# A change to a kernel

A Trainium2 kernel in raw Bass. Each change is traced through the code before it is run; then its result is given, and at the end why.

## The inputs

From the reference program:

~~~python
D_MODEL = 1024
BATCH = 1
SEQ = 256
DEPTH = 1
MEM_LEN = 256
EPS = 1e-6
M_HEADS = 4
M_DV = D_MODEL // 8
M_DQK = M_DV // 2
M_CONV = 4
M_CHUNK = 64
A_HEADS = 8
A_KV_HEADS = 2
A_DH = 64
WINDOW = 128
A_BLOCK = 128
X_HEADS = 4
X_DH = D_MODEL // X_HEADS
P_HEADS = 8
P_NKEYS = 128
P_EXPERTS = P_NKEYS * P_NKEYS
P_KEY_DIM = 128
P_TOPK = 16
P_TOKEN_BLOCK = 128
IN_SIZES = (M_HEADS * M_DQK, M_HEADS * M_DQK, M_HEADS * M_DV, M_HEADS * M_DV, M_HEADS, M_HEADS,
            A_HEADS * A_DH, A_KV_HEADS * A_DH, A_KV_HEADS * A_DH)
P_IN = sum(IN_SIZES)
MIX_WIDTH = M_HEADS * M_DV + A_HEADS * A_DH
DEPTH_2 = 2
SB_HEADS = 8
SB_HEAD_DIM = 64
SB_WIDTH = SB_HEADS * SB_HEAD_DIM
RET_HEADS = 4
RET_HEAD_DIM = 128
RET_WIDTH = RET_HEADS * RET_HEAD_DIM
EVEN_IN = 3 * SB_WIDTH + 4 * RET_WIDTH
GLA_HEADS = 4
GLA_DK = 128
GLA_DV = 256
GLA_K_WIDTH = GLA_HEADS * GLA_DK
GLA_V_WIDTH = GLA_HEADS * GLA_DV
GLA_GATE_RANK = 16
GLA_GATE_TAU = 16.0
D_FF = 2816
CONV_WIDTH = 3
def setup_inputs(seed=0):
    out = dict(first_inputs(seed))
    for name, value in second_inputs(seed + 1).items():
        if name != "x":
            out[name + "_2"] = value
    return out
def setup_inputs(seed=0):
    import zlib
    import numpy as np
    out = dict(_drawn_inputs(seed))
    spreads = {}
    factors = {'conv_b': 3.36,
     'b_igate': 64.0,
     'g_mhead': 4.32,
     'sinks': 2.995,
     'g_cross': 8.0,
     'g_mem': 8.0,
     'g_ffn': 31.894,
     'sb_q_gain_2': 8.0,
     'sb_k_gain_2': 8.0,
     'ret_out_gain_2': 4.913,
     'gla_b_alpha_2': 3.21,
     'gla_out_gain_2': 20.23,
     'ffn_conv_b_2': 8.0,
     'ffn_norm_g_2': 3.973}
    for name, (base, spread) in spreads.items():
        noise = np.random.default_rng([zlib.crc32(name.encode()), seed]).standard_normal(out[name].shape)
        drawn = base * np.exp(spread * noise) if base else spread * noise
        out[name] = __import__('jax').numpy.asarray(drawn.astype(out[name].dtype))
    for name, factor in factors.items():
        out[name] = (out[name] * factor).astype(out[name].dtype)
    return out
~~~

## The kernel

This version passes the check below. Parts that the changes do not touch are left out, as marked.

~~~python
from contextlib import ExitStack
import numpy as np
import concourse.bass as bass
from concourse import mybir
F32 = mybir.dt.float32
F32R = mybir.dt.float32r
U32 = mybir.dt.uint32
I32 = mybir.dt.int32
ALU = mybir.AluOpType
ACT = mybir.ActivationFunctionType
AX = mybir.AxisListType.X
P = 128
D = 1024
T = 256
TB = T // P
# ... lines 16 to 22 left out
NEG = -3.0e38
MASKED = -1.0e30
PAIRS = 64
UNITS = 2 * P
UNIT = KD * P
RAW_U = 4
HIGH_U = 3
LOW_U = 2
# ... lines 31 to 33 left out
WEIGHTS = [("in", 10), ("xk", 4), ("xv_a", 1), ("out", 4), ("xv_b", 1), ("xq", 4), ("xv_c", 2), ("xo", 4), ("pq", 8),
           ("even", 14), ("even_out", 4), ("up0", 22), ("down0", 11),
           ("odd", 13), ("odd_out", 4), ("up1", 22), ("down1", 11)]
SLOT_OF = {}
# ... lines 38 to 40 left out
BEFORE = SLOT_OF["even"]
# ... lines 42 to 53 left out
    _c += _n
N_ROWS = _c
CONST = {}
_c = 0
for _name, _n in [("ident", 128), ("ones", 128), ("iota", 128)]:
    CONST[_name] = (_c, _n)
    _c += _n
N_KEPT = _c
for _name, _n in [("causal", 128), ("strict", 128), ("negstrict", 128),
                  ("negones", 128), ("band", 256), ("sel", 512), ("cos", 128), ("sin", 128), ("decay", 1024),
                  ("tri64", 128), ("blk64", 128), ("half", 2)]:
    CONST[_name] = (_c, _n)
    _c += _n
N_CONST = _c
def residual_turns(stage, n, first, begun=0):
    return [(stage, 2 - begun), (f"norm{n}", 1), (stage, 1), (f"norm{n}", 1), (stage, 1), (f"norm{n}", 1), (first, 1), (f"norm{n}", 1)]
SPREAD_AT = (20, 41)
# ... lines 71 to 85 stand in the diff
    for q in range(PAIRS):
        out += [("sel", 1)] * (q in SPREAD_AT) + [("A", 1)] + [("keys", 4)] * (q == 0)
        out += [("G", len(groups_of(q)))] if groups_of(q) else []
    return out + [("peer", 4)]
TURNS = ([("norm0", 4), ("w_qk", 2), ("spread0", 1), ("w_gk", 1), ("w_aq", 2), ("w_av", 1), ("wscore", 6), ("w_v", 1), ("mcols", 1),
          ("mrow", 2), ("norm1", 4), ("w_v", 1), ("w_o", 1), ("mscore", 4), ("w_o", 1), ("spread1", 1), ("xk", 1), ("mout", 4),
# ... lines 92 to 98 stand in the diff
         + [("up0", 1), ("spread5", 1), ("up0", 20), ("res3", 4), ("norm6", 2), ("ga", 1), ("norm6", 2), ("odd", 2), ("spread6", 1),
            ("gx", 2), ("odd", 2), ("cum", 4), ("dec", 1), ("odd", 2), ("glaT", 4)]
         + 4 * [("gscore", 2), ("gstate", 2), ("odd", 1), ("gout", 2)] + [("odd", 2), ("gT", 2), ("res4", 1), ("gT", 2)]
         + residual_turns("res4", 7, "up1", 1)
         + [("up1", 1), ("spread7", 1), ("up1", 20), ("res5", 4)])
EVEN = [0, 1, 3, 4, 5, 6, 2]
PIECES = [1, 1, 4, 4, 1, 4, 2, 4]
SPREADS = [0, 1, 3, 5, 6, 7]
BEHIND = [0, 2, 3, 4, 5, 6, 7]
TURN_OF = {}
_seen = {}
for _name, _n in TURNS:
    for _i in range(_n):
        _c = len(TURN_OF)
        TURN_OF[_name, _seen.get(_name, 0)] = (_c % 8, _c // 8)
        _seen[_name] = _seen.get(_name, 0) + 1
class Steps:
# ... lines 116 to 122 left out
def program(nc, t):
    with ExitStack() as ctx:
# ... lines 125 to 151 left out
        RAW_AT = keep.at
# ... lines 153 to 214 left out
        v16 = p3("v16", 16, 16)
        i16 = p3("i16", 16, 16, dt=U32)
        i16f = p3("i16f", 16, 16)
        onehot = p3("onehot", 8, 16, 16)
        cand = p3("cand", 8, 256)
# ... lines 220 to 222 left out
        posf = p3("posf", 2, 8, 16)
# ... lines 224 to 228 left out
        raw_u = Area(RAW_AT)("raw_u", RAW_U, UNIT)
        aside = Area(RAW_AT + RAW_U * UNIT)
# ... lines 231 to 237 left out
        assert first_pair.at <= HIGH_AT
        units = Area(HIGH_AT)
        hi_u = units("hi_u", HIGH_U, UNIT, dt=F32R)
        lo_u = units("lo_u", LOW_U, UNIT, dt=F32R)
        OH_AT = units.at
        oh2 = units("oh2", 2, GROUP, P)
        oh1 = units("oh1", 2, GROUP, P)
        a_in = Area(OH_AT)("a_in", 4, 2 * T)
        spread_g = units("spread_g", TB, P, P)
        assert units.at == WORDS
        crossing = Area(XH)
        chi = crossing("chi", 2, 2, T, dt=F32R)
        clo = crossing("clo", 2, 2, T, dt=F32R)
        g_final = crossing("g_final", D)
        lo_up = crossing("lo_up", UNIT, dt=F32R)
        def pair_halves(q):
            return (chi0[:, :, :], clo0[:, :, :]) if q == 0 else (chi[:, q % 2, :, :], clo[:, q % 2, :, :])
# ... lines 255 to 261 stand in the diff
        ARENA2 = block2.at
        e4 = Area(ARENA2)
        ev = [None] * 7
        for i in (0, 1, 3, 4, 2, 5, 6):
            ev[i] = e4(f"ev{i}", TB, 512)
        sbW = Area(ARENA2)("sbW", 8, 384)
        sq4 = e4("sq4", TB, D)
        rot = e4("rot", TB, 8, P)
        sbqT = e4("sbqT", 4, T)
        sbkT = e4("sbkT", 4, T)
        rqT = e4("rqT", 4, T)
        rkT = e4("rkT", 4, T)
        sbA = e4("sbA", 4, 384)
        sbB = e4("sbB", 4, 384)
        sbL = e4("sbL", 4, 384)
        sbR = sbA
# ... lines 278 to 312 left out
        weights_used = sem("weights_used")
        params = sem("params_loaded")
        mem_loaded = sem("mem_loaded")
        S = sem
# ... lines 317 to 320 left out
        def _(sp):
            def weights(n):
                if RAW <= n < BEFORE or n >= BEFORE + RAW:
# ... lines 324 to 334 left out
            for n in range(3, BEFORE):
                weights(n)
            for u in range(UNITS):
                if u == UNITS - 4:
                    for i in range(2):
                        sp.wait_ge(S(f"aside{i}"), 16 * (PAIRS // 2))
                    sp.wait_ge(S("unit_used"), P + 2)
                    weights(BEFORE)
                if u < RAW_U:
                    sp.wait_ge(S("weights_split"), BEFORE - 2 + u // 2 + 1)
                else:
                    sp.wait_ge(S("unit_split"), u - RAW_U + 1)
                sp.dma_start(raw_u[:, u % RAW_U, :], t["experts"][u]).then_inc(S(f"unit_loaded{u % RAW_U}"), 16)
            for n in range(BEFORE + 1, N_SLOTS):
                if n < BEFORE + RAW:
                    sp.wait_ge(S("unit_split"), UNITS - RAW_U + 2 * (n - BEFORE))
# ... lines 351 to 359 left out
        def _(pool):
            pool.wait_ge(S("cross_done"), 1)
            pool.dma_start(keysT[:, :, :], t["keysT"]).then_inc(S("keys_loaded"), 16)
            def second_hots(g):
# ... lines 364 to 366 left out
                for j in range(GROUP):
                    at = GROUP * g + j
                    pool.tensor_scalar(oh2[:, g % 2, j, :], cst("iota"), sel_T[:, 1, at:at + 1], None, ALU.is_equal)                        .then_inc(S("oh2_made"), 1)
# ... lines 370 to 376 left out
            for q in range(PAIRS):
# ... lines 378 to 381 left out
                if q == 3:
                    b, u = TURN_OF["A", PAIRS - 1]
# ... lines 384 to 389 left out
            def scaled_ffn(layer):
                pool.wait_ge(S("spread_made"), 1 + layer)
                def u_part(m):
                    s_ = m % 2
# ... lines 394 to 398 left out
                    pool.tensor_tensor(upad[:, s_, 2:T + 2], u_raw[:, s_, :], spread[:, :], ALU.mult).then_inc(S("u_scaled"), 1)
# ... lines 400 to 412 left out
        def _(pe):
# ... lines 414 to 422 left out
            def drained(stage, *which):
                for i in which:
# ... lines 425 to 430 left out
            def freeing(ins):
                if cur.pop("free", False):
                    ins.then_inc(weights_used, 1)
# ... lines 434 to 447 left out
            def three(out, lhs, rhs, first, last, skip=False):
                freeing(pe.matmul(out, lhs[0], rhs[0], start=first, stop=False, skip_group_check=skip))
                pe.matmul(out, lhs[0], rhs[1], start=False, stop=False, skip_group_check=skip)
                return pe.matmul(out, lhs[1], rhs[0], start=False, stop=last, skip_group_check=skip)
# ... lines 452 to 611 left out
            def residual(stage, name, n, first, slot_of, outs, ready={}, between=None, opening=None):
# ... lines 613 to 626 left out
                of = cur["b"]
# ... lines 628 to 633 left out
                cur["b"] = of
# ... lines 635 to 666 left out
                        a = hd * T + dc * P
                        mm = pe.matmul(bank[:, dc * T:(dc + 1) * T], vx[:, kb, a:a + P], xT[:, hd, kb, :],
                                       start=(kb == 0), stop=(kb == 1))
                close(mm)
            residual("res1", "xo", 3, "pq", ("pq", 0), outs_T, ready={2 * hd: [("xout", hd)] for hd in range(4)})
            pe.wait_ge(S("keys_loaded"), 16)
            def key_products(tb, part):
                drained("pq", *range(4 * part, 4 * part + 4))
                for g in (2 * part, 2 * part + 1):
                    bank = open_("keys", 4 * part + 2 * tb + g % 2)
                    for c in range(4):
                        lst = 4 * g + c
                        mm = pe.matmul(bank[:, c * P:(c + 1) * P], pqT[:, lst, tb * P:(tb + 1) * P],
                                       keysT[:, lst % 2, :], start=True, stop=True)
                    close(mm)
            for part in range(2):
                for i in range(max(1, 4 * part), 4 * part + 4):
# ... lines 684 to 692 stand in the diff
            def unit_done(ins, u):
                if 0 < u < UNITS - 1:
                    ins.then_inc(S("unit_used"), 1)
                else:
                    freeing(ins)
            def down_unit(u, out):
                w = unit(u)
                for k in range(KD):
                    if u == 0 and k % 2 == 0:
                        pe.wait_ge(S("xn_split"), k // 2 + 1)
                    kp = slice(k * P, (k + 1) * P)
                    mm = pe.matmul(out, w[0][:, kp], xh[:, k, :], start=(k == 0), stop=False)
                    if k == 0:
                        unit_done(mm, u)
                    pe.matmul(out, w[0][:, kp], xl[:, k, :], start=False, stop=False)
                    mm = pe.matmul(out, w[1][:, kp], xh[:, k, :], start=False, stop=(k == KD - 1))
# ... lines 709 to 716 left out
            for q in range(PAIRS):
                if q in SPREAD_AT:
# ... lines 719 to 721 left out
                    for i, src in enumerate((ef[:, tb, 0, :, :], ef[:, tb, 1, :, :], gate[:, tb, :])):
# ... lines 723 to 726 left out
                of = cur["b"]
                down_unit(2 * q, bank[:, 0:T])
                if q == 0:
                    for tb in range(TB):
                        key_products(tb, 1)
# ... lines 732 to 734 left out
                cur["b"] = of
# ... lines 736 to 738 left out
            banks, of = [], []
            for i in range(4):
                banks.append(open_("peer", i))
                of.append(cur["b"])
            def up_half(c, w, half, tb):
# ... lines 744 to 750 left out
                if c == P - 1:
                    cur["b"] = of[2 * half + tb]
# ... lines 753 to 764 left out
            last = [unit(P + P - 2)]
            for half in range(2):
                for j in range(2):
                    if half == 0 and j == 1:
                        last.append(unit(P + P - 1))
                    for tb in range(TB):
# ... lines 771 to 774 left out
                        mm = up_half(P - 2 + j, last[j], half, tb)
# ... lines 776 to 849 left out
            for i in range(14):
# ... lines 851 to 854 left out
                elif i == 6:
                    stick_scores(0)
                elif i == 9:
# ... lines 858 to 860 left out
                elif i == 11:
# ... lines 862 to 874 left out
            def ffn(layer, res):
# ... lines 876 to 879 left out
                banks, of = [], []
                for i in range(4):
                    banks.append(open_(res, i))
                    of.append(cur["b"])
                for i in range(11):
                    w = slot(f"down{layer}", i, D, 2)
                    pe.wait_ge(S("ffn_gated"), 22 * layer + 2 * i + 2)
                    for half in range(2):
                        for tb in range(TB):
# ... lines 889 to 896 left out
                            if i == 10:
                                cur["b"] = of[2 * half + tb]
# ... lines 899 to 910 left out
            of = cur["b"]
# ... lines 912 to 921 left out
            cur["b"] = of
            close(mm)
            free_slot()
            def odd(i, between=None):
                w = slot("odd", 1 + i)
                bank = open_("odd", i)
                of = cur["b"]
# ... lines 929 to 932 left out
                cur["b"] = of
                close(mm)
                free_slot()
            def scaled_heads():
                for tb in range(TB):
                    for q, src in enumerate((qg, kg)):
# ... lines 939 to 952 left out
            for tb in range(TB):
                for q, m in enumerate(("tri64", "blk64")):
# ... lines 955 to 1001 left out
            def first_of_res4():
                w = slot("odd_out", 0)
                bank = open_("res4", 0)
                of = cur["b"]
# ... lines 1006 to 1018 left out
                cur["b"] = of
# ... lines 1020 to 1026 left out
        def _(act):
            a = Steps(act, S("scalar_done"))
            A = nc.scalar.activation
            def full(stage, i):
                bank, b, u = turn(stage, i)
                act.wait_ge(bank_full[b], u + 1)
                return bank
# ... lines 1034 to 1037 left out
            def drained(stage, *which):
                for i in which:
# ... lines 1040 to 1049 left out
            def split_hi(n):
                act.wait_ge(loaded[n % RAW], 16 * (n // RAW + 1))
                if n >= HIGH:
                    act.wait_ge(weights_used, n - HIGH + 1)
                a(A(whi[:, n % HIGH, :], raw[:, n % RAW, :], ACT.Copy), S("weights_hi"))
            def point(m):
                if m + 2 < N_SLOTS and not BEFORE <= m + 2 < BEFORE + 2:
                    split_hi(m + 2)
            def norm_hi(n, i):
                bank = full(f"norm{n}", i)
                for c in range(2):
                    k = 2 * i + c
                    a(A(normed[n][0][:, k, :], bank[:, c * T:(c + 1) * T], ACT.Copy, scale=gain(n, k)),
# ... lines 1063 to 1071 left out
            def mix_hi(stage, i, c, tok):
                bank = full(stage, i)
                a(A(xh[:, c:c + (2 if tok is None else 4), slice(0, T) if tok is None else slice(tok * P, (tok + 1) * P)],
                    bank[:, :].rearrange("p (c t) -> p c t", c=2 if tok is None else 4), ACT.Copy), S("high_made"))
            act.wait_ge(S("mlstm_ones"), 1)
            a(A(xs[:, 0:1], mv[:, 0, 0, P:P + 1], ACT.Copy))
            act.wait_ge(params, 16)
            for i in range(4):
# ... lines 1080 to 1083 left out
                a(A(whi[:, 0, place], raw[:, 0, place], ACT.Copy), S("weights_hi") if i == 3 else S("first_high"))
# ... lines 1085 to 1105 left out
            by_token(lambda tb: av[:, tb, :], full("w_av", 0), ACT.Copy, "w_av", 0, P)
            split_hi(8)
            def values(i):
                bank = full("w_v", i)
                by_token(lambda tb: mv[:, tb, 2 * i:2 * i + 2, 0:P], bank, ACT.Copy, "w_v", i)
# ... lines 1111 to 1130 left out
            def output_gates(i):
                bank = full("w_o", i)
                by_token(lambda tb: mo[:, tb, i * T:(i + 1) * T], bank, ACT.Copy, "w_o", i)
# ... lines 1134 to 1140 left out
            for hd in range(4):
                bank = full("mout", hd)
                drain(A(mnum[:, hd, :, :], bank[:, 0:2 * (P + 1)].rearrange("p (b d) -> p b d", b=2), ACT.Copy), "mout", hd)
            split_hi(13)
            for hd in range(8):
                bank = full("wT", hd)
                drain(A(wT[:, hd, :], bank[:, 0:384], ACT.Copy), "wT", hd)
# ... lines 1148 to 1156 left out
            def memory_values(i):
                bank = full("xv", i)
                by_token(lambda tb: vx[:, tb, i * T:(i + 1) * T], bank, ACT.Copy, "xv", i, r=mem_root)
# ... lines 1160 to 1184 left out
            for i in range(4):
                point(SLOT_OF["xq"] + i)
                bank = full("xq", i)
                drain(A(xqT[:, 2 * i:2 * i + 2, :], bank[:, :].rearrange("p (c t) -> p c t", c=2), ACT.Copy), "xq", i)
# ... lines 1189 to 1195 left out
                                bias=small[:, 208 + j:209 + j], accum_out=small[:, 216 + j:217 + j])
                        if c == 0:
                            a(ins)
                    drain(ins, "xscore", 2 * g + tb)
            for i in range(2):
                point(SLOT_OF["xv_c"] + i)
                memory_values(2 + i)
            for hd in range(4):
                bank = full("xT", hd)
                drain(A(xT[:, hd, :, :], bank[:, :].rearrange("p (k t) -> p k t", k=2), ACT.Copy), "xT", hd)
            for hd in range(4):
                mix_hi("xout", hd, 2 * hd, None)
            residual("res1", "xo", 3)
            act.wait_ge(S("cross_done"), 1)
            def keys_out(k):
                part, tb, g = k // 4, k // 2 % 2, 2 * (k // 4) + k % 2
# ... lines 1212 to 1241 stand in the diff
                act.wait_ge(S("coef_made"), q + 1)
                if q >= 3:
                    act.wait_ge(S("unit_used"), P + 2 * (q - 2) + 2)
                a(A(by_block(pair_halves(q)[0]), spread_g[:, :, 2 * q:2 * q + 2, :], ACT.Copy), S("coef_high"))
            for q in range(PAIRS):
                for k in range(2):
                    if q + k:
                        unit_hi(2 * q + 2 + k)
                    if q == PAIRS - 1 and k == 0:
                        coef_high(0)
                if q in GATE_AT:
                    part = GATE_AT.index(q)
                    act.wait_ge(S("gate_diff"), part + 1)
                    x = gate[:, part // 2, HALF * (part % 2):HALF * (part % 2 + 1)]
                    a(A(x, x, ACT.Exp), S("gate_exp"))
                if q in SPREAD_AT:
                    tb = SPREAD_AT.index(q)
                    bank = full("sel", tb)
                    drain(A(sel_T[:, :, tb * P:(tb + 1) * P], bank[:, 0:3 * P].rearrange("p (c t) -> p c t", c=3), ACT.Copy),
# ... lines 1261 to 1270 left out
            for q in range(PAIRS):
                for k in range(2):
                    if 2 * q + 2 + k < P:
                        unit_hi(P + 2 * q + 2 + k)
                    if k == 0 and q + 1 < PAIRS:
                        coef_high(q + 1)
                    if k == 0 and q + 2 == PAIRS:
                        split_hi(BEFORE)
            def even(n):
                split_hi(BEFORE + n)
            def even_out(i):
                bank = full("even", i)
                dst = ev[EVEN[i // 2]]
                by_token(lambda tb: dst[:, tb, (i % 2) * T:(i % 2 + 1) * T], bank, ACT.Silu if i in (10, 11) else ACT.Copy, "even", i)
# ... lines 1285 to 1311 left out
            for k in range(4):
                bank = full("sbT", k)
                dst = (sbqT, sbkT)[k % 2][:, :, (k // 2) * P:(k // 2 + 1) * P]
                drain(A(dst, bank[:, :].rearrange("p (c t) -> p c t", c=4), ACT.Copy, scale=small[:, 240 + k % 2:241 + k % 2]),
# ... lines 1316 to 1335 left out
            for k in range(4):
                bank = full("retT", k)
                dst = (rqT, rkT)[k % 2][:, :, (k // 2) * P:(k // 2 + 1) * P]
                drain(A(dst, bank[:, :].rearrange("p (c t) -> p c t", c=4), ACT.Copy), "retT", k)
# ... lines 1340 to 1357 left out
            def ffn(layer):
                up = f"up{layer}"
                point(SLOT_OF[up])
                for m in range(22):
# ... lines 1362 to 1365 left out
                    a(A(u_raw[:, s, :], bank[:, 0:T], ACT.Copy), S("u_copied"))
# ... lines 1367 to 1371 left out
                    if m:
                        drained(up, m - 1)
                        a(A(gh[:, m - 1, :], gated[:, (m - 1) % 2, :], ACT.Copy), S("gated_high"))
                drained(up, 21)
                a(A(gh[:, 21, :], gated[:, 1, :], ACT.Copy), S("gated_high"))
# ... lines 1377 to 1392 left out
            def odd_drain(i):
                bank = full("odd", i)
                by_token(lambda tb: ov[i // 2][:, tb, (i % 2) * T:(i % 2 + 1) * T], bank, ACT.Silu if i >= 8 else ACT.Copy, "odd", i)
# ... lines 1396 to 1407 left out
            for tb in range(TB):
                bank = full("cum", 2 * tb)
                a(A(lb[:, tb, :], bank[:, :], ACT.Copy))
# ... lines 1411 to 1421 left out
            for tb in range(TB):
                for q in range(2):
                    bank = full("glaT", 2 * tb + q)
                    dst = (qgT, kgT)[q][:, :, tb * P:(tb + 1) * P]
                    drain(A(dst, bank[:, :].rearrange("p (c t) -> p c t", c=4), ACT.Copy), "glaT", 2 * tb + q)
            odd_hi(7)
            for hd in range(4):
                odd_drain(5 + hd)
                odd_hi(8 + hd)
                for tb in range(TB):
                    bank = full("gout", 2 * hd + tb)
                    drain(A(og[:, tb, hd * T:(hd + 1) * T], bank[:, 0:T], ACT.Copy), "gout", 2 * hd + tb)
# ... lines 1434 to 1447 left out
        def _(dve):
            v = Steps(dve, S("vector_done"))
            V = nc.vector
            def full(stage, i):
                bank, b, u = turn(stage, i)
                dve.wait_ge(bank_full[b], u + 1)
                return bank
# ... lines 1455 to 1458 left out
            def drained(stage, *which):
                for i in which:
# ... lines 1461 to 1464 left out
            def inv_root(n):
                dve.wait_ge(S("squares"), TB * sum(PIECES[:n + 1]))
                ss = small[:, 0:8].rearrange("p (b i) -> p b i", b=TB)[:, :, 0:PIECES[n]]
                v(V.tensor_reduce(small[:, 8:10], ss, AX, ALU.add))
                v(V.tensor_scalar(small[:, 8:10], small[:, 8:10], 1.0 / D, EPS, ALU.mult, ALU.add), S("means"))
# ... lines 1470 to 1492 left out
            def by_spread(dst, bank, stage, i, r=spread):
                drain(V.tensor_tensor(dst, bank[:, :].rearrange("p (c t) -> p c t", c=2),
                                      r[:, :].unsqueeze(1).to_broadcast([P, 2, T]), ALU.mult), stage, i)
            def split_lo(n):
                dve.wait_ge(S("weights_hi"), n + 1)
                if n >= LOW:
                    dve.wait_ge(weights_used, n - LOW + 1)
                v(V.tensor_tensor(wlo[:, n % LOW, :], raw[:, n % RAW, :], whi[:, n % HIGH, :].bitcast(F32), ALU.subtract),
                  S("weights_split"))
            def point(m):
                if m + 1 < N_SLOTS and m + 1 != BEFORE:
                    split_lo(m + 1)
# ... lines 1505 to 1514 left out
            def add_residual(stage, name, n, between=None):
                for i in range(4):
# ... lines 1517 to 1519 left out
                    drain(V.tensor_tensor(piece, bank[:, :].rearrange("p (b n) -> p b n", b=2), piece, ALU.add), stage, i)
# ... lines 1521 to 1525 left out
            def add_ffn(stage):
                for half in range(2):
                    for tb in range(TB):
                        bank = full(stage, 2 * half + tb)
                        piece = h[:, tb, half * 512:(half + 1) * 512]
                        drain(V.tensor_tensor(piece, bank[:, :], piece, ALU.add), stage, 2 * half + tb)
# ... lines 1532 to 1545 left out
            split_lo(1)
            inv_root(0)
            split_lo(2)
            split_lo(3)
# ... lines 1550 to 1553 left out
            def conv(c):
                for j in range(4):
                    src, w = qkpad[:, c, j:j + T], col("conv_w", 4 * c + j)
                    if j == 0:
                        v(V.tensor_scalar(qkT[:, c, :], src, w, col("conv_b", c), ALU.mult, ALU.add))
                    else:
                        v(V.scalar_tensor_tensor(out=qkT[:, c, :], in0=src, scalar=w, in1=qkT[:, c, :],
                                                 op0=ALU.mult, op1=ALU.add), S("conv_sum") if j == 3 else None)
            conv(0)
            split_lo(4)
# ... lines 1564 to 1566 left out
            v(V.tensor_scalar(gates[0:4, 3, :], gates[0:4, 3, :], col("b_f")[0:4, :], None, ALU.add))
# ... lines 1568 to 1570 left out
            v(V.tensor_scalar(gates[0:4, 1, :], gates[0:4, 1, :], col("b_i")[0:4, :], None, ALU.add))
# ... lines 1572 to 1574 left out
            split_lo(5)
# ... lines 1576 to 1578 left out
            v(V.tensor_tensor_scan(gates[0:4, 4, :], gates[0:4, 0, :], gates[0:4, 3, :], 0.0, ALU.mult, ALU.add))
# ... lines 1580 to 1582 left out
            v(V.tensor_tensor(gates[0:4, 6, :], gates[0:4, 7, :], gates[0:4, 4, :], ALU.add), S("gates_ready"))
            by_spread(aqT[:, 2:4, :], full("w_aq", 1), "w_aq", 1)
            split_lo(6)
# ... lines 1586 to 1588 left out
            def window_masked(g):
                bank = full("wscore", g)
                nh, w = (4, P) if g < 2 else (2, T)
                mask = (cst("band")[:, P:T] if g < 2 else cst("band")).unsqueeze(1).to_broadcast([P, nh, w])
                drain(V.tensor_tensor(wS[:, g * 512:(g + 1) * 512].rearrange("p (h k) -> p h k", h=nh),
                                      bank[:, :].rearrange("p (h k) -> p h k", h=nh), mask, ALU.add), "wscore", g)
            for g in range(4):
                window_masked(g)
            split_lo(7)
# ... lines 1598 to 1602 left out
            sink = row("sinks").unsqueeze(1).to_broadcast([P, 2, 8])
# ... lines 1604 to 1610 left out
            def key_maxima(g):
                bank = full("mrow", g)
                for c in range(2):
# ... lines 1614 to 1616 left out
                    last = V.tensor_scalar(mE[:, hd, T:T + P], bank[:, c * T + P:(c + 1) * T], mcol[:, 4 + hd:5 + hd], 0.0,
                                           ALU.subtract, ALU.max)
                    if c == 0:
                        v(last)
                drain(last, "mrow", g)
            key_maxima(0)
            split_lo(8)
# ... lines 1624 to 1626 left out
            split_lo(9)
            norm_lo(1, 2)
            norm_lo(1, 3)
            split_lo(10)
            dve.wait_ge(S("mlstm_exp"), 1)
            def mask_diag(x, n, mask, sig=None):
                d = x.rearrange("p h (b t) -> p h b t", t=P)
                m = mask.unsqueeze(1).to_broadcast([P, n, P])
# ... lines 1635 to 1643 left out
            split_lo(11)
            def window_normalized(tb):
                dve.wait_ge(S("window_exp"), tb + 1)
                sums = small[:, 144 + 8 * tb:152 + 8 * tb]
                v(V.tensor_tensor(sums, sums, small[:, 160 + 8 * tb:168 + 8 * tb], ALU.add))
                v(V.reciprocal(sums, sums))
                x = (wS[:, 0:1024] if tb == 0 else wS[:, 1024:3072]).rearrange("p (h k) -> p h k", h=8)
                v(V.tensor_tensor(x, x, sums.unsqueeze(2).to_broadcast([P, 8, P * (tb + 1)]), ALU.mult), S("window_probs"))
# ... lines 1652 to 1654 left out
            split_lo(12)
# ... lines 1656 to 1667 left out
            def per_head(x, r, hds, d):
                return r.rearrange("p (h b) -> p h b", h=hds).unsqueeze(3).to_broadcast([P, hds, TB, d])
# ... lines 1670 to 1672 left out
            split_lo(13)
            v(V.tensor_reduce(small[:, 184:192].rearrange("p (h b) -> p h b", h=4), sqv, AX, ALU.add))
            v(V.tensor_scalar(small[:, 184:192], small[:, 184:192], 1.0 / P, EPS, ALU.mult, ALU.add), S("head_means"))
# ... lines 1676 to 1678 left out
            split_lo(14)
# ... lines 1680 to 1687 left out
            split_lo(15)
# ... lines 1689 to 1704 left out
            for tb in range(TB):
# ... lines 1706 to 1710 left out
                v(V.tensor_tensor(x, x, r.unsqueeze(2).to_broadcast([P, 4, T]), ALU.mult), S("cross_probs"))
            for hd in range(4):
                mix_lo("xout", hd, 2 * hd, None)
            add_residual("res1", "xo", 3)
            signal("cross_done")
            def normed_x(j):
                x = tmp[:, j % 2, :].rearrange("p (c t) -> p c t", c=2)
                v(V.tensor_tensor(x, nh1[:, 2 * j:2 * j + 2, :].bitcast(F32), nl1[:, 2 * j:2 * j + 2, :].bitcast(F32), ALU.add))
                v(V.tensor_tensor(x, x, spread[:, :].unsqueeze(1).to_broadcast([P, 2, T]), ALU.mult), S("xn_made"))
            def normed_x_low(j):
                dve.wait_ge(S("xn_high"), j + 1)
                v(V.tensor_tensor(xl[:, 2 * j:2 * j + 2, :], tmp[:, j % 2, :].rearrange("p (c t) -> p c t", c=2),
                                  xh[:, 2 * j:2 * j + 2, :].bitcast(F32), ALU.subtract), S("xn_split"))
            io = cst("iota")[:, 0:16]
            of_tb = {0: ks0, 1: ks1}
            def lists(which, tb):
                return (of_tb[tb], v16, i16, 8) if which == 0 else (cand, top, pos, 4)
            def best8(which, tb, part, half):
                x, vals, _, n = lists(which, tb)
# ... lines 1730 to 1738 stand in the diff
                x, vals, _, n = lists(which, tb)
                for l in range(n * part, n * part + n):
                    last = V.match_replace(x[:, l, :], vals[:, l, 0:8], x[:, l, :], NEG)
                v(last)
            def pick(tb, part, s_, which):
                hs = slice(4 * part, 4 * part + 4)
# ... lines 1745 to 1758 stand in the diff
                gt = gate[:, tb, HALF * part:HALF * (part + 1)].rearrange("p (h k) -> p h k", h=4)
# ... lines 1760 to 1806 stand in the diff
                if i == 0:
                    inv_root(3)
                elif i == 3:
                    take_spread(3, spread)
                    normed_x(0)
                    normed_x(1)
                elif i == 4:
                    normed_x_low(0)
                    normed_x(2)
                    normed_x_low(1)
                elif i == 5:
                    normed_x(3)
                    normed_x_low(2)
                    normed_x_low(3)
                for step in range(done, before.get(i, done)):
                    route(0, step)
                done = before.get(i, done)
            def unit_lo(u):
                dve.wait_ge(S("unit_high"), u + 1)
                if u >= LOW_U:
                    dve.wait_ge(S("unit_used"), u - LOW_U + 1)
                v(V.tensor_tensor(low_unit(u), raw_u[:, u % RAW_U, :], hi_u[:, u % HIGH_U, :].bitcast(F32), ALU.subtract),
                  S("unit_split"))
            def first_hots(g):
                if g % (P // GROUP) == 0:
                    drained("sel", g // (P // GROUP))
                if g >= 2:
                    full("G", g - 2)
                for j in range(GROUP):
                    at = GROUP * g + j
                    last = V.tensor_scalar(oh1[:, g % 2, j, :], cst("iota"), sel_T[:, 0, at:at + 1], sel_T[:, 2, at:at + 1],
                                           ALU.is_equal, ALU.mult)
                v(last, S("oh1_made"))
            def coef(q):
                dve.wait_ge(S(f"back{q % 4}"), 16 * (q // 4 + 1))
                x = spread_g[:, :, 2 * q:2 * q + 2, :]
                v(V.tensor_tensor(x, x, a_in[:, q % 4, :].rearrange("p (c b t) -> p b c t", c=2, b=TB), ALU.mult), S("coef_made"))
            def coef_low(q):
                dve.wait_ge(S("coef_high"), q + 1)
# ... lines 1846 to 1852 stand in the diff
                unit_lo(2 * q + 1)
                for g in groups_of(q)[1:]:
                    first_hots(g)
                if q == PAIRS - 1:
                    drained("G", *range(T // GROUP - 8, T // GROUP))
                    coef(0)
                    coef(1)
                for step in ROUTE[q][1::2]:
                    route(*step)
                unit_lo(2 * q + 2)
                if q + 1 < PAIRS:
                    for g in groups_of(q + 1)[:1]:
                        first_hots(g)
            coef_low(0)
            for q in range(PAIRS):
                unit_lo(P + 2 * q + 1)
                if q + 2 < PAIRS:
                    coef(q + 2)
# ... lines 1871 to 1878 stand in the diff
                    piece = h[:, tb, half * 512:(half + 1) * 512]
                    ins = V.tensor_tensor(piece, bank[:, :], piece, ALU.add)
                    drain(ins, "peer", 2 * half + tb)
            signal("peer_added")
            for i in range(4):
                norm_lo(4, i)
            split_lo(BEFORE + 1)
            dve.wait_ge(S("final_squares"), 2)
            v(V.tensor_scalar(small[:, 16:18], small[:, 14:16], 1.0 / D, EPS, ALU.mult, ALU.add), S("final_means"))
            split_lo(BEFORE + 2)
            dve.wait_ge(S("final_roots"), 1)
            v(V.reciprocal(small[:, 20:22], small[:, 18:20]))
            dve.wait_ge(S("final_loaded"), 16)
            for tb in range(TB):
                v(V.scalar_tensor_tensor(out=h[:, tb, :], in0=h[:, tb, :], scalar=small[:, 20 + tb:21 + tb], in1=g_final[:, :],
                                         op0=ALU.mult, op1=ALU.mult), S("block1_done"))
            split_lo(BEFORE + 3)
# ... lines 1896 to 1902 left out
            def rotary(q):
                drained("even", 4 + 2 * q, 5 + 2 * q)
                cs = [cst(n_).rearrange("p (b d) -> p b d", b=TB).unsqueeze(2).to_broadcast([P, TB, 4, HALF]) for n_ in ("cos", "sin")]
# ... lines 1906 to 1913 left out
                v(V.tensor_tensor(y[:, :, :, 1, :], y[:, :, :, 1, :], part, ALU.add), S("roped"))
            def stick_logs(grp):
                zs = [turn(f"sbz{grp}", c)[0] for c in range(4)]
                dve.wait_ge(S("sb_log"), grp + 1)
                for c in range(4):
                    v(V.scalar_tensor_tensor(out=sbL[:, c, :], in0=zs[c][:, 0:384], scalar=0.0, in1=sbA[:, c, :],
                                             op0=ALU.max, op1=ALU.add))
# ... lines 1921 to 1923 left out
            def stick_exponents(grp):
                for c in range(4):
                    bank = full(f"sbR{grp}", c)
                    drain(V.tensor_tensor(sbR[:, c, :], bank[:, 0:384], sbB[:, c, :], ALU.add), f"sbR{grp}", c)
# ... lines 1928 to 1931 left out
            def even(n):
                split_lo(BEFORE + n)
            def head_squares_of(q):
                drained("even", 2 * q, 2 * q + 1)
                for tb in range(TB):
                    x, y, at = halves(q, tb)
                    v(V.tensor_tensor(y, x, x, ALU.mult))
                    v(V.tensor_reduce(small[:, at:at + 8], y, AX, ALU.add))
# ... lines 1940 to 1943 left out
            v(V.tensor_scalar(small[:, 256:288], small[:, 256:288], 1.0 / HALF, EPS, ALU.mult, ALU.add))
# ... lines 1945 to 1949 left out
            for tb in range(TB):
                for q in range(2):
                    x, y, at = halves(q, tb)
                    v(V.tensor_tensor(y, x, small[:, at:at + 8].unsqueeze(2).to_broadcast([P, 8, HALF]), ALU.mult), S("sb_normed"))
# ... lines 1954 to 1973 left out
            v(V.tensor_tensor(gates_of, gates_of, row("ret").unsqueeze(1).to_broadcast([P, 8, P]), ALU.mult))
# ... lines 1975 to 1977 left out
            v(V.tensor_reduce(small[:, 288:296].rearrange("p (h b) -> p h b", h=4), rs, AX, ALU.add))
            v(V.tensor_scalar(small[:, 288:296], small[:, 288:296], 1.0 / P, EPS, ALU.mult, ALU.add), S("ret_means"))
# ... lines 1980 to 1998 left out
            def ffn(layer):
# ... lines 2000 to 2008 left out
                for m in range(22):
                    s_ = m % 2
# ... lines 2011 to 2019 left out
                    for j in range(3):
                        w = col(f"cw{layer}", 3 * m + j)
                        src = upad[:, s_, j:j + T]
                        if j == 0:
                            v(V.tensor_scalar(fc[:, s_, :], src, w, col(f"cb{layer}", m), ALU.mult, ALU.add))
                        else:
                            v(V.scalar_tensor_tensor(out=fc[:, s_, :], in0=src, scalar=w, in1=fc[:, s_, :],
                                                     op0=ALU.mult, op1=ALU.add), S("u_sum") if j == 2 else None)
# ... lines 2028 to 2038 left out
            for half in range(2):
                for tb in range(TB):
                    bank = full("res3", 2 * half + tb)
                    piece = h[:, tb, half * 512:(half + 1) * 512]
                    drain(V.tensor_tensor(piece, bank[:, :], piece, ALU.add), "res3", 2 * half + tb)
                    if half and tb == 0:
                        norm_lo(6, 0)
            def odd(i):
                split_lo(SLOT_OF["odd"] + 1 + i)
# ... lines 2048 to 2080 left out
            def head_squares(hd):
# ... lines 2082 to 2085 left out
                v(V.tensor_reduce(sums_[:, hd, :], sqx[:, 0:2, :], AX, ALU.add))
# ... lines 2087 to 2096 left out
            for hd in range(4):
# ... lines 2098 to 2103 left out
                for ch in (1, 2):
                    add = full("gstate", 2 * hd + 1)[:, 0:T] if ch == 1 else bank[:, T:2 * T]
                    v(V.scalar_tensor_tensor(out=st[:, ch, :], in0=st[:, ch - 1, :],
                                             scalar=decT[:, 4 * hd + ch:4 * hd + ch + 1], in1=add,
                                             op0=ALU.mult, op1=ALU.add), S("state_ready"))
# ... lines 2109 to 2113 left out
            v(V.tensor_scalar(small[:, 296:304], small[:, 296:304], 1.0 / T, EPS, ALU.mult, ALU.add), S("gla_means"))
# ... lines 2115 to 2146 left out
    for hd in range(4):
# ... lines 2148 to 2154 left out
    for hd in range(4):
# ... lines 2156 to 2166 left out
def pack(inp):
    g = {k: np.asarray(v) for k, v in inp.items()}
    one = lambda k: g[k].reshape(g[k].shape[1:]) if g[k].shape[0] == 1 else g[k]
    def slots(w):
        out = []
        for a in range(0, w.shape[1], 256):
            piece = w[:, a:a + 256]
            piece = np.pad(piece, ((0, 0), (0, 256 - piece.shape[1])))
            out.append(piece.reshape(KD, P, 256).transpose(1, 0, 2).reshape(P, -1))
# ... lines 2176 to 2223 left out
def build(nc, arrays):
# ... lines 2225 to 2227 left out
    t["aside"] = nc.dram_tensor("aside", (PAIRS, P, 2 * T), F32, kind="Internal").ap()
# ... lines 2229 to 2238 left out
~~~

## The check

Each version is built for the chip and then run in the instruction-level simulator with its race detector on. The run must end, and the outputs must be finite and agree with the reference within bounds. A version can fail by a data race, a semaphore race, a deadlock, NaN or inf, wrong values, a read of memory that it has not written, or a refusal by the build. The simulator fills memory that was never written with NaN and refuses most reads of bytes that still belong to an earlier tile.

## Change 1, to the kernel above

~~~diff
--- before.py
+++ after.py
@@ -71,15 +71,18 @@
 def groups_of(q):
     done = [min(max(8 * (p - SPREAD_AT[0] - 1) // 5, 0), T // GROUP) for p in (q - 1, q)]
     return list(range(*done))
-STEPS = 19
-FIRST_STEPS = 2
+STEPS = 22
+FIRST_STEPS = 3
 _steps = [(0, s) for s in range(FIRST_STEPS, STEPS - 1)]
 for _k in range(1, 4):
     _steps += [(_k, s) for s in range(2)] + [(_k - 1, STEPS - 1)] + [(_k, s) for s in range(2, STEPS - 1)]
 _steps.append((3, STEPS - 1))
+SHORT = (1, 2, 5, 6, STEPS - 2, STEPS - 1)
 ROUTE = [[] for _ in range(PAIRS)]
-for _i, _s in enumerate(_steps):
-    ROUTE[_i // 2 if _i < 36 else 18 + (_i - 36) * 3 // 5].append(_s)
+_done = 0
+for _s in _steps:
+    ROUTE[_done // 4 if _done < 72 else 18 + (_done - 72) * 22 // 76].append(_s)
+    _done += 1 if _s[1] in SHORT else 2
 GATE_AT = [next(q for q in range(PAIRS) if (k, STEPS - 2) in ROUTE[q]) for k in range(4)]
 def peer_turns():
     out = []
@@ -92,7 +95,7 @@
           ("xk", 1), ("wT", 8), ("xk", 1), ("wout", 2), ("xk", 1), ("hmT", 2), ("xv", 1)]
          + [("res0", 2), ("norm2", 1), ("res0", 1), ("norm2", 1), ("res0", 1), ("norm2", 1), ("xv", 1), ("norm2", 1), ("xq", 1)]
          + [("xq", 3), ("xscore", 4), ("xv", 2), ("xT", 4), ("xout", 4)] + residual_turns("res1", 3, "pq")
-         + [("pq", 1), ("spread3", 1), ("pq", 2), ("keys", 4), ("pq", 4)] + peer_turns()
+         + [("pq", 1), ("spread3", 1), ("pq", 3), ("keys", 4), ("pq", 3)] + peer_turns()
          + [("norm4", 4), ("even", 6), ("sbT", 4), ("even", 1), ("sbz0", 4), ("even", 3), ("sbR0", 4), ("retT", 4), ("sbz1", 4),
             ("even", 2), ("rscore", 4), ("sbR1", 4), ("rout", 4), ("even", 2), ("sbout", 1), ("rT", 2), ("sbout", 1)]
          + residual_turns("res2", 5, "up0")
@@ -255,7 +258,7 @@
         def by_block(x):
             return x.rearrange("p c (b t) -> p b c t", b=TB)
         def low_unit(u):
-            return lo_up[:, :] if u > P and u % 2 else lo_u[:, u % LOW_U, :]
+            return lo_u[:, (u + 1) % LOW_U, :] if u <= P else lo_up[:, :] if u % 2 else lo_u[:, 0, :]
         block2 = Area(BLOCK2)
         nh2 = block2("nh2", KD, T, dt=F32R)
         nl2 = block2("nl2", KD, T, dt=F32R)
@@ -684,9 +687,9 @@
                     chunk_T("pq", i, "pq", i, normed[3])
                     if i == 1:
                         spread_roots(3)
-                if part == 0:
-                    for tb in range(TB):
-                        key_products(tb, part)
+                    if i == 4:
+                        for tb in range(TB):
+                            key_products(tb, 0)
             def unit(u):
                 pe.wait_ge(S("unit_split"), u + 1)
                 return hi_u[:, u % HIGH_U, :], low_unit(u)
@@ -1212,30 +1215,33 @@
                 bank = full("keys", k)
                 drain(A((ks0, ks1)[tb][:, 4 * g:4 * g + 4, :], bank[:, :].rearrange("p (c t) -> p c t", c=4), ACT.Copy, scale=root[:, tb:tb + 1]),
                       "keys", k)
+            def unit_hi(u):
+                act.wait_ge(S(f"unit_loaded{u % RAW_U}"), 16 * (u // RAW_U + 1))
+                if u >= HIGH_U:
+                    act.wait_ge(S("unit_used"), u - HIGH_U + 1)
+                a(A(hi_u[:, u % HIGH_U, :], raw_u[:, u % RAW_U, :], ACT.Copy), S("unit_high"))
             for i in range(8):
                 point(SLOT_OF["pq"] + i)
+                if i == 7:
+                    act.wait_ge(weights_used, BEFORE - 1)
+                    for u in range(2):
+                        unit_hi(u)
                 bank = full("pq", i)
                 drain(A(pqT[:, 2 * i:2 * i + 2, :], bank[:, :].rearrange("p (c t) -> p c t", c=2), ACT.Copy), "pq", i)
                 if i in (3, 4, 5):
                     for j in {3: (0, 1), 4: (2,), 5: (3,)}[i]:
                         act.wait_ge(S("xn_made"), j + 1)
                         a(A(xh[:, 2 * j:2 * j + 2, :], tmp[:, j % 2, :].rearrange("p (c t) -> p c t", c=2), ACT.Copy), S("xn_high"))
-                if i == 3:
+                if i == 4:
                     rooted(3)
                     for k in range(4):
                         keys_out(k)
-            def unit_hi(u):
-                act.wait_ge(S(f"unit_loaded{u % RAW_U}"), 16 * (u // RAW_U + 1))
-                if u >= HIGH_U:
-                    act.wait_ge(S("unit_used"), u - HIGH_U + 1)
-                a(A(hi_u[:, u % HIGH_U, :], raw_u[:, u % RAW_U, :], ACT.Copy), S("unit_high"))
             def spread_out(g):
                 bank = full("G", g)
                 tb, at = GROUP * g // P, GROUP * g % P
                 drain(A(spread_g[:, tb, :, at:at + GROUP], bank[:, :].rearrange("p (t i) -> p i t", t=GROUP), ACT.Copy),
                       "G", g)
-            for u in range(3):
-                unit_hi(u)
+            unit_hi(2)
             for k in range(4, 8):
                 keys_out(k)
             def coef_high(q):
@@ -1730,9 +1736,9 @@
                 for l in range(n * part, n * part + n):
                     last = V.max(vals[:, l, 8 * half:8 * half + 8], x[:, l, :])
                 v(last)
-            def places(which, tb, part, half):
+            def places(which, tb, part, half, share=0, shares=1):
                 x, vals, idx, n = lists(which, tb)
-                for l in range(n * part, n * part + n):
+                for l in range(n * part + n * share // shares, n * part + n * (share + 1) // shares):
                     last = V.max_index(idx[:, l, 8 * half:8 * half + 8], vals[:, l, 8 * half:8 * half + 8], x[:, l, :])
                 v(last)
             def strike(which, tb, part):
@@ -1745,14 +1751,12 @@
                 if which == 2:
                     v(V.tensor_reduce(ef[:, tb, s_, hs, :], onehot[:, hs, :, :], AX, ALU.add))
                     return
-                for hd in range(4 * part, 4 * part + 4):
-                    if which == 0:
-                        last = V.tensor_tensor(onehot[:, hd, :, :], posf[:, s_, hd, :].unsqueeze(2).to_broadcast([P, 16, 16]),
-                                               io.unsqueeze(1).to_broadcast([P, 16, 16]), ALU.is_equal)
-                    else:
-                        last = V.tensor_tensor(onehot[:, hd, :, :], onehot[:, hd, :, :],
-                                               i16f[:, 2 * hd + s_, :].unsqueeze(1).to_broadcast([P, 16, 16]), ALU.mult)
-                v(last)
+                if which == 0:
+                    v(V.tensor_tensor(onehot[:, hs, :, :], posf[:, s_, hs, :].unsqueeze(3).to_broadcast([P, 4, 16, 16]),
+                                      io.unsqueeze(1).unsqueeze(1).to_broadcast([P, 4, 16, 16]), ALU.is_equal))
+                else:
+                    of = i16f[:, 8 * part:8 * part + 8, :].rearrange("p (h s) k -> p h s k", s=2)[:, :, s_, :]
+                    v(V.tensor_tensor(onehot[:, hs, :, :], onehot[:, hs, :, :], of.unsqueeze(2).to_broadcast([P, 4, 16, 16]), ALU.mult))
             def route(k, step):
                 tb, part = k // 2, k % 2
                 hs = slice(4 * part, 4 * part + 4)
@@ -1760,47 +1764,47 @@
                 if step == 0:
                     drained("keys", 4 * part + 2 * tb, 4 * part + 2 * tb + 1)
                     best8(0, tb, part, 0)
-                elif step == 1:
-                    places(0, tb, part, 0)
-                elif step == 2:
+                elif step in (1, 2):
+                    places(0, tb, part, 0, step - 1, 2)
+                elif step == 3:
                     strike(0, tb, part)
-                elif step == 3:
+                elif step == 4:
                     best8(0, tb, part, 1)
-                elif step == 4:
-                    places(0, tb, part, 1)
-                elif step == 5:
-                    for hd in range(4 * part, 4 * part + 4):
-                        last = V.tensor_tensor(cand[:, hd, :].rearrange("p (a b) -> p a b", a=16),
-                                               v16[:, 2 * hd, :].unsqueeze(2).to_broadcast([P, 16, 16]),
-                                               v16[:, 2 * hd + 1, :].unsqueeze(1).to_broadcast([P, 16, 16]), ALU.add)
-                    v(last)
-                elif step == 6:
+                elif step in (5, 6):
+                    places(0, tb, part, 1, step - 5, 2)
+                elif step == 7:
+                    of = v16[:, 8 * part:8 * part + 8, :].rearrange("p (h s) k -> p h s k", s=2)
+                    v(V.tensor_tensor(cand[:, hs, :].rearrange("p h (a b) -> p h a b", a=16),
+                                      of[:, :, 0, :].unsqueeze(3).to_broadcast([P, 4, 16, 16]),
+                                      of[:, :, 1, :].unsqueeze(2).to_broadcast([P, 4, 16, 16]), ALU.add))
+                elif step == 8:
                     best8(1, tb, part, 0)
-                elif step == 7:
+                elif step == 9:
                     places(1, tb, part, 0)
-                elif step == 8:
+                elif step == 10:
                     strike(1, tb, part)
+                elif step == 11:
                     best8(1, tb, part, 1)
-                elif step == 9:
+                elif step == 12:
                     places(1, tb, part, 1)
-                elif step == 10:
+                elif step == 13:
                     lists_ = slice(8 * part, 8 * part + 8)
                     v(V.tensor_copy(i16f[:, lists_, :], i16[:, lists_, :]))
                     v(V.tensor_scalar(posab[:, 0, hs, :], pos[:, hs, :], 4, None, ALU.logical_shift_right))
                     v(V.tensor_scalar(posab[:, 1, hs, :], pos[:, hs, :], 15, None, ALU.bitwise_and))
                     v(V.tensor_copy(posf[:, :, hs, :], posab[:, :, hs, :]))
-                elif step < 17:
-                    pick(tb, part, (step - 11) // 3, (step - 11) % 3)
-                elif step == 17:
+                elif step < 20:
+                    pick(tb, part, (step - 14) // 3, (step - 14) % 3)
+                elif step == 20:
                     v(V.tensor_tensor(gt, top[:, hs, :], top[:, hs, 0:1].to_broadcast([P, 4, 16]), ALU.subtract), S("gate_diff"))
-                elif step == 18:
+                elif step == 21:
                     dve.wait_ge(S("gate_exp"), k + 1)
                     gs = small[:, 304:308]
                     v(V.tensor_reduce(gs, gt, AX, ALU.add))
                     v(V.reciprocal(gs, gs))
                     v(V.tensor_tensor(gt, gt, gs.unsqueeze(2).to_broadcast([P, 4, 16]), ALU.mult),
                       S("routed") if part == 1 else None)
-            before = {6: 1, 7: FIRST_STEPS}
+            before = {7: FIRST_STEPS}
             done = 0
             for i in range(8):
                 point(SLOT_OF["pq"] + i)
@@ -1846,7 +1850,9 @@
                 hi, lo = pair_halves(q)
                 v(V.tensor_tensor(by_block(lo), spread_g[:, :, 2 * q:2 * q + 2, :], by_block(hi).bitcast(F32), ALU.subtract),
                   S("coef_low"))
+            dve.wait_ge(weights_used, BEFORE - 2)
             unit_lo(0)
+            full("pq", 7)
             for q in range(PAIRS):
                 for step in ROUTE[q][0::2]:
                     route(*step)
@@ -1871,8 +1877,7 @@
                 if q + 1 < PAIRS:
                     coef_low(q + 1)
                     unit_lo(P + 2 * q + 2)
-                if q + 2 == PAIRS:
-                    split_lo(BEFORE)
+            split_lo(BEFORE)
             for half in range(2):
                 for tb in range(TB):
                     bank = full("peer", 2 * half + tb)
~~~

### Trace

1. Hunks in the diff's order.
 - Step table: `STEPS` 22, `FIRST_STEPS` 3; `ROUTE` filled by weighted `_done`; `GATE_AT` follows.
 - `TURNS`: five `pq` turns before the first `keys`, three after.
 - `low_unit`: which of `lo_u[0]`, `lo_u[1]`, `lo_up` holds unit u.
 - PE: `key_products(tb, 0)` moves behind `pq` 4.
 - ACT: `unit_hi(0)`, `unit_hi(1)` move ahead of the drain of `pq` 7, behind `weights_used`; `keys_out(0..3)` moves to i == 4.
 - DVE `places`: a share of the lists.
 - DVE `pick`: one 4-D instruction for four heads (`onehot`, `posf`, `i16f`).
 - DVE `route`: renumbered, `places(0, ...)` in two steps, `cand` in one instruction; `before = {7: 3}`.
 - DVE before the pair loop: wait on `weights_used`, `unit_lo(0)`, `full("pq", 7)`.
 - DVE: `split_lo(BEFORE)` moves behind the up loop.

2. Turn order. `residual_turns("res1", 3, "pq")` holds one `pq`; then 1 + 3 + 3 gives eight, as before. PE order is pq0, pq1, spread3, pq2, pq3, pq4, keys 0–3, pq5–7, and the loop calls the keys at `if i == 4`. This agrees with the table. Bank reuse, eight turns back: keys 1 follows pq0, keys 2 the last norm3, keys 3 pq1, pq5 follows spread3, pq7 follows pq3. All of those are drained without needing a later PE stage. No cycle arises here.

3. Weight slots. `WEIGHTS` before `even` sums to 10+4+1+4+1+4+2+4+8 = 38, so `BEFORE` is 38 and pq7 is slot 37. `HIGH` is in the omitted part. The waits fit HIGH = 3 with slots of 2048 columns and units of 1024: `hi_u[0]`, `hi_u[1]` cover `whi[0]` (slot 36); `hi_u[2]` and `lo_u[0]` cover `whi[1]` (slot 37); `lo_u[1]` begins `whi[2]` (slot 35).

4. Does ACT write `hi_u[0]` too early? `act.wait_ge(weights_used, BEFORE - 1)` waits for 37. The increment rides on the first matmul after a slot is freed, so 37 comes with pq7's first matmul, when slot 36 has been read; the Trainium skill's TensorE page states that matmuls complete in program order. DVE's read of `whi` 36 precedes `weights_split` 37, on which the load of units 0 and 1 waits. pq7's first matmul needs split 37, whose high half ACT made at i = 5, so ACT does not wait on itself. `unit_hi(2)` stays behind the drain of pq7. Under that layout this closes.

5. Does `unit_lo(0)` write under pq7? New slots are u=0 to `lo_u[1]`, u=1 to `lo_u[0]`. `dve.wait_ge(weights_used, BEFORE - 2)` gives 36, slot 35 finished, which covers `lo_u[1]`. `unit_lo(1)` comes after `full("pq", 7)`, which covers `lo_u[0]`. For u=2, `unit_used >= 1` says unit 1's first matmul is done, so unit 0 has been read. At the switch: 127 in `lo_u[0]`, 128 in `lo_u[1]`, 129 in `lo_up`, 130 in `lo_u[0]` after `unit_used >= 129`. Units 254 and 255 use `lo_u[0]` and `lo_up`. Closed.

6. `split_lo(BEFORE)` now follows `unit_lo(255)`. It needs `weights_hi` 39, which ACT gives at q = 62, and its `wlo` write comes after the last `coef_low` on the same engine. The preceding `unit_lo(255)` needs `unit_used` 254, which unit 254's first matmul supplies before PE asks for unit 255. No wait is left without its increment.

7. Operands. `places` with share 1 of 2 at part 0 runs l = 4..7; the two shares cover eight lists. The `pick` operands are [P, 4, 16, 16]: `posf` broadcast along the last axis, `io` along two, `i16f` of one side along the third. They match the old per-head loops element for element. The `cand` operands match too: first side over a, second over b.

8. Now the order in which DVE runs the steps. The loop is unchanged: `for step in ROUTE[q][0::2]:` first, then, after `unit_lo(2 * q + 1)` and others, `for step in ROUTE[q][1::2]:`. With two entries per q this is list order. With three it runs entries 0, 2, then 1. Can the weighted table give three?
 `_done // 4`, weight 1 for steps 1, 2, 5, 6, 20, 21, otherwise 2:
 (0,3) at 0 and (0,4) at 2: q0.
 (0,5) at 4, (0,6) at 5, (0,7) at 6: q1, three entries.
 Run order at q1: 5, 7, 6. Step 7 reads `v16` only and step 6 writes `i16` from unchanged `ks0`, so this swap is harmless.
 (0,8) at 8 up to (0,19) at 30: two each for q2..q7.

9. q8: (0,20) at 32, (1,0) at 33, (1,1) at 35; then `_done` is 36. `ROUTE[8]` = [(0,20), (1,0), (1,1)], executed as (0,20), (1,1), (1,0).
 Step (1,1) is `places(0, 0, 1, 0, 0, 2)`: `V.max_index(idx[:, l, 0:8], vals[:, l, 0:8], x[:, l, :])` for l = 8..11. Its `vals` are written by (1,0), `best8(0, 0, 1, 0)`, which runs afterwards. Part 0 wrote only lists 0..7. So `i16[:, 8:12, 0:8]` comes from whatever lay in `v16` there, and no later step redoes those indices. Whether those bytes were used by an earlier phase rests on the layout of `p3`, which is left out.

10. q9: (0,21) at 36, (1,2) at 37, (1,3) at 38; executed as (0,21), (1,3), (1,2). Step (1,3) is `strike`, replacing the eight largest of each list by `NEG` = -3e38. Then (1,2), `places` for l = 12..15, searches the struck lists for those eight values. They are gone, so the indices for lists 12..15 cannot be right. This fault rests on printed lines alone.

11. Do the wrong indices reach the output? Step 13 copies `i16` to `i16f`, `pick` sums it into `ef`, the `sel` turn turns it into `sel_T`, and both `first_hots` and `second_hots` compare it with `iota`. Heads 4 to 7 of token block 0 therefore select wrong or no experts for their best keys. The comparisons yield 0 or 1, and `i16` is integer, so the damage stays finite: misplaced gates in `spread_g`, then in `h`.

12. Remaining schedule. q10 runs 4, 6, 5, harmless. q17 is [(1,19), (1,20), (2,0)], executed 19, (2,0), 20; the blocks differ. q18 is [(2,1), (1,21), (2,2)], all before `sel` at q = 20. `GATE_AT[0]` is 8 and `GATE_AT[1]` is 17; each `gate_diff` comes before the step that waits on `gate_exp`, so nothing hangs. All misordered steps sit on DVE's own queue through `v`, so the inversion is ordered, merely in the wrong order, and the race detector has nothing to report.

13. Weighing. The moves of units and keys hold under the fitted layout. The three-entry `ROUTE[q]` under `[0::2]`, `[1::2]` is a certain fault on every schedule: index search before its maxima at q8, and after the strike at q9. It should show as wrong expert choice with finite outputs. The smaller possibility is that the early read of `v16` at q8 falls on bytes never written and is reported as such.

Verdict before the run: it gives wrong values (chance of passing: 4 in 100).

### Result

The version read memory that it had not written, or went out of bounds.

~~~text
RuntimeError: Attempt to read data for sbuf tensor v16_91 (id: 48) accessed memory that's potentially conflicting with
  - memh_69 (line 143, 
~~~

## Trying a fix

Step 9 found this fault: `v16_91` is the `v16` that (1,1) reads at q8, and `memh_69` (line 143, cut there) the earlier owner. A repair must keep list order at three entries, curing step 10 too; splitting `ROUTE[q]` contiguously does that without altering the weighting.

~~~diff
--- before.py
+++ after.py
@@ -1855,5 +1855,5 @@
             full("pq", 7)
             for q in range(PAIRS):
-                for step in ROUTE[q][0::2]:
+                for step in ROUTE[q][:(len(ROUTE[q]) + 1) // 2]:
                     route(*step)
                 unit_lo(2 * q + 1)
@@ -1864,5 +1864,5 @@
                     coef(0)
                     coef(1)
-                for step in ROUTE[q][1::2]:
+                for step in ROUTE[q][(len(ROUTE[q]) + 1) // 2:]:
                     route(*step)
                 unit_lo(2 * q + 2)
~~~

Lists of one or two entries split as before; three entries run 0, 1, then 2, so every `best8` precedes its `places` and every `strike` follows them. The new risk is a gate wait before `unit_lo(2 * q + 1)`: (0,21), (1,21) and (2,21) fall one q after their `gate_diff`, and (3,21) stays in the second part of q39. No cycle appears. A fault in the left-out layout could still show. Chance of passing: 82 in 100.

The patched version passed the check.

The pass confirms that list order removes the refused read, and no further fault appeared; the patched version was not run on a chip. The patch cures the fault. Two entries still run before `unit_lo(2 * q + 1)` and one after where a pair holds three, so it gives up no part of the change. The gate wait of (0,21) before `unit_lo(2 * q + 1)` was not new, as entry 0 of q9 already ran there; only those of (1,21) and (2,21) moved. The `strike` order of q9 was mended in the same run and not tested alone, nor was any other hunk.

## Why change 1 failed

The rule is the check's own, given above the change: most reads of bytes that still belong to an earlier tile are refused. It decides the case because no printed step writes lists 8 to 11 of `v16` before `best8` of step (1,0), and that step ran after their reader.

Before the change a pair held at most two entries, by `_i // 2` and `* 3 // 5`, and with two the strided slices keep list order.

A chip would be harmed (not run): by the code, DVE would search for stale values, and at q = 9 `strike` would precede `places` for lists 12 to 15.

The trace in hindsight. Step 9 found the very read but left its result open: it "rests on the layout of `p3`, which is left out". Step 13 then ranked it as "the smaller possibility" behind wrong values. No layout was needed. No printed step writes `v16` lists 8 to 11 before (1,0); given that, the bytes were either never written or last written as another tile, and the check's stated rules reject both cases. The read at q = 8 also comes before the fault of step 10 at q = 9, so of the two it had to fail first.

Step 11's "the damage stays finite" assumed that the run reaches the outputs.

Step 10's second fault, `strike` ahead of the search, is real by the code but was not reached by the failing run; the patched version does not have it, since (1,2) then runs before (1,3). The three-entry pairs named in steps 8, 9, 10 and 12 recount to the same entries, but the list is not complete: q20 is [(2,5), (2,6), (2,7)], q29 is [(3,1), (2,21), (3,2)] and q31 is [(3,5), (3,6), (3,7)]. Their inversions are harmless in the same way as those of q1 and q18.

To carry over. When a schedule table changes how many entries share a slot, expand the slices that consume it (`[0::2]`, `[1::2]`) for the new lengths. If a read then precedes the first write under its name, and it is among the most reads that the check refuses, forecast the refusal of that read, as unwritten bytes or as an earlier tile's, not the wrong values that would follow later.
